# A change to a kernel

A Trainium2 kernel in Tile. Each change is traced through the code before it is run; then its result is given, and at the end why.

## The inputs

From the reference program:

~~~python
D_MODEL = 1024
BATCH = 1
SEQ = 512
DEPTH = 2
GRID_W = 64
CTX_LEN = 256
EPS = 1e-6
HEAD_DIM = 64
D_MIX = D_MODEL
W_GROUP = D_MIX // 4
SSD_HEADS = W_GROUP // HEAD_DIM
SSD_GROUPS = 2
SSD_STATE = 64
SSD_CONV = 5
SSD_CHUNK = 128
SSD_XBC = W_GROUP + 2 * SSD_GROUPS * SSD_STATE
COLS_A = W_GROUP + SSD_XBC + 2 * SSD_HEADS
HY_CH = W_GROUP
HY_ORDER = 2
HY_SHORT = 3
HY_EMB = 33
HY_BANDS = (HY_EMB - 1) // 2
HY_FILT = 64
HY_TARGET = 1e-2
HY_FAST_PCT = 0.3
HY_SLOW_PCT = 1.5
HY_MAX_DECAY = math.log(HY_TARGET) / HY_FAST_PCT
HY_MIN_DECAY = math.log(HY_TARGET) / HY_SLOW_PCT
COLS_B = (HY_ORDER + 1) * HY_CH
ATT_HEADS = W_GROUP // HEAD_DIM
ATT_KV = 2
COLS_ATT = ATT_HEADS * HEAD_DIM + 2 * ATT_KV * HEAD_DIM
WINDOW = 128
BLOCK = 128
ROPE_THETA = 10000.0
OFF_B = COLS_A
OFF_C = OFF_B + COLS_B
OFF_D = OFF_C + COLS_ATT
D_IN = OFF_D + COLS_ATT
D_FF = 4 * D_MODEL
kernel_name = 'hybrid_parallel_groups_flow_block'
~~~

The reference program's inputs, by name, type and shape:

~~~text
x: float32 [1, 512, 1024]
c: float32 [1, 1024]
ctx: float32 [1, 256, 1024]
c_ctx: float32 [1024]
w_mod: float32 [2, 1024, 6144]
b_mod: float32 [2, 6144]
norm_mix_pre: float32 [2, 1024]
norm_mix_post: float32 [2, 1024]
norm_mlp_pre: float32 [2, 1024]
norm_mlp_post: float32 [2, 1024]
w_in: float32 [2, 1024, 2568]
w_out: float32 [2, 1024, 1024]
ssd_conv_w: float32 [2, 5, 512]
ssd_conv_b: float32 [2, 512]
ssd_a_log: float32 [2, 2, 4]
ssd_dt_bias: float32 [2, 2, 4]
ssd_d: float32 [2, 4]
ssd_norm: float32 [2, 256]
hy_conv_w: float32 [2, 3, 768]
hy_conv_b: float32 [2, 768]
hy_w1: float32 [2, 33, 64]
hy_b1: float32 [2, 64]
hy_freq1: float32 [2, 64]
hy_w2: float32 [2, 64, 64]
hy_b2: float32 [2, 64]
hy_freq2: float32 [2, 64]
hy_w3: float32 [2, 64, 1024]
hy_b3: float32 [2, 1024]
hy_bias: float32 [2, 2, 256]
attn_sink: float32 [2, 4]
q_norm: float32 [2, 64]
k_norm: float32 [2, 64]
mlp_w1: float32 [2, 1024, 4096]
mlp_w2: float32 [2, 4096, 1024]
~~~

## The kernel

This version passes the check below. Parts that the changes do not touch are left out, as marked.

~~~python
import itertools
import math
from contextlib import ExitStack
import numpy as np
import concourse.bass as bass
import concourse.tile as tile
from concourse import mybir
from concourse.masks import make_identity
from concourse._compat import with_exitstack
F32 = mybir.dt.float32
F32R = mybir.dt.float32r
BF16 = mybir.dt.bfloat16
# ... lines 13 to 16 left out
ADD, SUB, MUL = ALU.add, ALU.subtract, ALU.mult
D = 1024
SEQ = 512
CTX = 256
NTOK = SEQ + CTX
NT = NTOK // 128
DEPTH = 2
# ... lines 24 to 34 left out
WU = 264
# ... lines 36 to 38 left out
P_N = 110
# ... lines 40 to 45 left out
def hilo(v):
    h = hi12(np.asarray(v, np.float64).astype(np.float32))
    lo = hi12((np.asarray(v, np.float64) - h).astype(np.float32))
# ... lines 49 to 93 left out
    row = np.repeat(np.arange(SEQ // GRID_W, dtype=f32), GRID_W)
# ... lines 95 to 109 left out
def layout(inp):
    f = {k: np.ascontiguousarray(v) for k, v in inp.items()}
    L = DEPTH
# ... lines 113 to 120 left out
    pp = np.zeros((L, 128, P_N), np.float32)
# ... lines 122 to 125 left out
    pp[:, :, P_HW:P_HW + 18] = f["hy_conv_w"].reshape(L, 3, 6, 128).transpose(0, 3, 2, 1).reshape(L, 128, 18)
    pp[:, :, P_HB:P_HB + 6] = cols(f["hy_conv_b"], 6)
    pp[:, :, P_HBIAS:P_HBIAS + 4] = f["hy_bias"].reshape(L, 4, 128).transpose(0, 2, 1)
    pp[:, :, P_NMIX:P_NMIX + 8] = cols(f["norm_mix_pre"], 8)
    pp[:, :, P_NMLP:P_NMLP + 8] = cols(f["norm_mlp_pre"], 8)
    bm = f["b_mod"].reshape(L, 6, 8, 128)[:, [0, 1, 3, 4]]
    pp[:, :, P_BM:P_BM + 32] = bm.transpose(0, 3, 1, 2).reshape(L, 128, 32)
    pp[:, :, P_SN:P_SN + 2] = cols(f["ssd_norm"], 2)
    pp[:, :, P_B3:P_B3 + 8] = cols(f["hy_b3"], 8)
    a["pf"] = np.stack([f[nm].reshape(128) for nm in ("hy_b1", "hy_b2", "hy_freq1", "hy_freq2")], axis=1)
    a["pp"] = pp
    a["rows"] = np.concatenate([f["ssd_dt_bias"].reshape(L, 8), f["ssd_a_log"].reshape(L, 8), f["ssd_d"],
                                f["attn_sink"], f["q_norm"], f["k_norm"]], axis=1)
    a.update(shape_constants())
    return {k: np.ascontiguousarray(v) for k, v in a.items()}
MARKS = None
PRIO_W = 4000
PM = (3, 2, 1)
SF = (5, 6, 8, 8)
W0 = (3, 2)
ME = (4, 1, 2)
# ... lines 147 to 154 stand in the diff
def cut(x, c0, n):
    return x[0][:, c0:c0 + n] if c0 < SEQ else x[1][:, c0 - SEQ:c0 - SEQ + n]
class K:
    def __init__(self, tc, A, out, taps, ctx, nlayers=DEPTH):
        self.tc, self.nc, self.A, self.out, self.taps = tc, tc.nc, A, out, taps
        self.nl = nlayers
        P = lambda n, b, **kw: ctx.enter_context(tc.tile_pool(name=n, bufs=b, **kw))
        self.cst = P("cst", 1)
        self.lp = P("lp", 1)
        self.raw_p = P("raw", 3)
# ... lines 165 to 170 stand in the diff
        self.slots = {}
    def weave(self, *gens):
        live = [[g, n, self.st, self.lab] for g, n in gens]
        while live:
            for e in list(live):
                self.st = e[2]
                self.mark(e[3])
                for _ in range(e[1]):
                    if next(e[0], self) is self:
                        live.remove(e)
                        break
                e[2], e[3] = self.st, self.lab
    def do(self, *gens):
        for g in gens:
            for _ in g:
                pass
    def mark(self, label):
        self.lab = label
        if MARKS is not None:
            MARKS.append((label, int(self.nc.get_next_instruction_name().split("-")[-1])))
# ... lines 191 to 193 left out
    def push(self, name, tags, side="left", psum=False):
        kw = dict(space=bass.MemoryType.PSUM) if psum else dict(side=side)
        pool = self.tc.alloc_tile_pool(name=self.nm(name), bufs=1, reuse_waits="tile", **kw)
        for tag, v in tags.items():
            assert tag not in self.slots, tag
            self.slots[tag] = (pool,) + v
        return pool, list(tags)
    def pop(self, h):
        h[0].release()
        for t in h[1]:
            del self.slots[t]
    def a(self, tag, shape=None, dt=None):
        pool, w, d, b = self.slots[tag]
        shape = [128] + list((shape,) if isinstance(shape, int) else shape or (w,))
        assert int(np.prod(shape[1:])) <= w, (tag, shape)
        return pool.tile(shape, dt or d, tag=tag, name=self.nm(tag), bufs=b)
    def t2(self, shape=(128, 512), dt=F32):
        return self.t2_p.tile(list(shape), dt, tag="t", name=self.nm("t"))
    def sm(self, n, dt=F32, tag="s", bufs=None):
        if n > 8:
            bufs = {"s": 4, "ry": 2}.get(tag, 1)
        return self.sm_p.tile([128, n], dt, tag=f"{self.st}{tag}{n}", name=self.nm("s"), bufs=bufs)
    def pg(self):
        return self.a("pg")
    def hi(self, dst, src, eng="act"):
        if eng == "act":
            self.nc.scalar.activation(dst, src, AF.Copy)
        else:
            self.nc.vector.tensor_copy(dst, src)
    def lo(self, dst, src, h):
        self.nc.vector.tensor_tensor(dst, src, h.bitcast(F32), SUB)
# ... lines 225 to 233 left out
        for _ in range(3):
# ... lines 235 to 245 left out
    def mm3(self, out, ah, al, bh, bl, first, last):
        mm = self.nc.tensor.matmul
        mm(out, ah, bh, start=first, stop=False)
        mm(out, ah, bl, start=False, stop=False)
        mm(out, al, bh, start=False, stop=last)
    def tap(self, name, ap, where=None):
        if name in self.taps:
            o = self.taps[name]
            self.nc.sync.dma_start(o if where is None else o[where], ap)
    def plan(self):
        A, U = self.A, []
        for l in range(self.nl):
# ... lines 258 to 263 left out
            for ab, f, q in self.mlp_order():
                c, r = 512 * f + 256 * q, 512 * f
                if ab == "a":
                    U.append(((l, "a", f, q), [[A["mlp_w1"][l][512 * hf:512 * hf + 512, c:c + 256]] for hf in range(2)]))
                else:
                    U.append(((l, "b", f, q), [[A["mlp_w2"][l][r + 256 * hf:r + 256 * hf + 256, 512 * q:512 * q + 512]]
                                               for hf in range(2)]))
        self.units = U
        self.upos = {k: i for i, (k, _) in enumerate(U)}
        self.utiles = {}
# ... lines 274 to 279 left out
    def load_units(self, upto, prio=PRIO_W):
        nc = self.nc
        with self.tc.high_priority(offset=prio):
            while self.unext <= min(upto, len(self.units) - 1):
                key, halves = self.units[self.unext]
# ... lines 285 to 291 stand in the diff
                    else:
                        sp = self.wsp_p.tile([128, 2, nk, wd], F32R, tag="w", name=self.nm("w"))
                    n = 0
                    for ap in pcs:
                        w = ap.shape[1]
                        nc.sync.dma_start(raw[:, :, n:n + w], ap.rearrange("(k p) n -> p k n", p=128))
                        n += w
                    self.hi(sp[:, 0, :, :n], raw[:, :, :n])
                    self.lo(sp[:, 1, :, :n], raw[:, :, :n], sp[:, 0, :, :n])
                    hs.append(sp)
                self.utiles[key] = hs
                self.unext += 1
    def unit(self, *key, ahead=1):
        self.load_units(self.upos[key] + ahead)
        hs = self.utiles[key]
        def w(part, k, c0, n):
            return hs[k // 4][:, part, k % 4, c0:c0 + n]
        return w
    def tform(self, w, c0, XT, block, m=128):
        p = self.pg()
# ... lines 312 to 326 left out
    def setup(self):
# ... lines 328 to 339 left out
        self.one = self.cst.tile([128, 1], F32, name="one")
# ... lines 341 to 344 left out
        self.pp = []
        for l in range(self.nl):
            t = self.cst.tile([128, P_N], F32, name=f"pp{l}")
            nc.sync.dma_start(t, A["pp"][l])
            self.pp.append(t)
        self.tri = self.cst.tile([128, 5, 128], F32, name="tri")
        self.rope = self.cst.tile([128, 2, 4, 64], F32, name="rope")
        self.wmask = self.cst.tile([128, 384], F32R, name="wmask")
        self.rows = self.cst.tile([128, DEPTH, R_N], F32, name="rows")
        self.xd = self.tc.dram_tile([NTOK, D], F32, name="xd")
        self.us_d = [self.tc.dram_tile([6, 128, NTOK], F32, name=f"us{l}") for l in range(self.nl)]
# ... lines 356 to 361 stand in the diff
        self.gates = {}
    def setup2(self):
        nc, A = self.nc, self.A
        nc.sync.dma_start(self.tri.rearrange("p a b -> p (a b)"), A["tri"])
        nc.sync.dma_start(self.rope.rearrange("p a b c -> p (a b c)"), A["rope"])
        nc.gpsimd.dma_start(self.wmask, A["wmask"])
        for l in range(self.nl):
            nc.sync.dma_start(self.rows[:, l, :], A["rows"][l:l + 1].to_broadcast([128, R_N]))
    def mod_section(self, l, s):
        self.mark("mod_section")
        nc = self.nc
        self.st = "m"
        p = self.a("pmod" if "pmod" in self.slots else "pn" if "pn" in self.slots else "pg")
        for k in range(8):
# ... lines 376 to 380 left out
            yield
        ms = []
        for hf in range(2):
# ... lines 384 to 389 left out
    def mod_sums(self, l, s, hf):
        nc = self.nc
        acc = self.a("x", (2, 512))
        for kp in range(4):
            self.mark("mod_section")
            raw = self.raw_p.tile([128, 2, 512], F32, tag="r", name=self.nm("r"))
            c0 = 1024 * s + 512 * hf
            nc.sync.dma_start(raw, self.A["w_mod"][l, 256 * kp:256 * kp + 256, c0:c0 + 512].rearrange("(k p) n -> p k n", p=128))
            for k in range(2):
                for c in range(2):
                    sc = self.scT[:, 2 * kp + k, c:c + 1]
# ... lines 401 to 417 left out
    def mod_cols(self, l, s, idx, gain=None):
        nc = self.nc
        if self.in_mlp:
# ... lines 421 to 424 left out
            for k in range(8):
                c0 = 128 * (k % 4)
# ... lines 427 to 441 left out
        self.mods[l, idx] = o
# ... lines 443 to 451 left out
        for m, pr, rows in ms:
# ... lines 453 to 467 left out
    def mod_list(self, l):
        return [self.mod_gate(l, 2, "norm_mix_post"), self.mod_cols(l, 3, 2), self.mod_cols(l, 4, 3, P_NMLP),
                self.mod_gate(l, 5, "norm_mlp_post")]
    def mod_first(self, l):
        return [self.mod_cols(l, 0, 0), self.mod_cols(l, 1, 1, P_NMIX)]
# ... lines 473 to 478 left out
        self.st = "r"
# ... lines 480 to 485 left out
    def new_xt(self, halves=(0, 1), need=True):
        return [[(self.a(f"xl{h}"), self.a(f"xc{h}") if need else None) for h in halves for _ in range(4)] for _ in range(2)]
    def push_xt(self, halves=(0, 1), need=True):
        tags = {}
        for h in halves:
            tags[f"xl{h}"] = (SEQ, F32R, 8)
            if need:
                tags[f"xc{h}"] = (CTX, F32R, 8)
        return self.push("xt", tags)
    def pre_pair(self, xr2, pair, XT, a, sh, eng):
        nc = self.nc
        w = 0 if pair < 2 else 1
        c0 = 256 * pair
# ... lines 499 to 516 left out
        self.st = "f"
# ... lines 518 to 533 left out
        self.st = "f"
# ... lines 535 to 549 left out
        self.h2 = src
# ... lines 551 to 562 left out
        self.st = "f"
# ... lines 564 to 630 left out
    def conv(self, acc, ps, n, w, b, taps):
# ... lines 632 to 636 left out
        for j in range(taps):
# ... lines 638 to 640 left out
            t0, t1 = max(0, -s), n - max(0, s)
# ... lines 642 to 656 left out
    def hyena(self, l, n, off, YT):
# ... lines 658 to 661 left out
        nk = n // 128
        nt = h // 128
# ... lines 664 to 671 left out
        for o in range(2):
            ft = {}
            def ftab(sg, tcx, hl, kc):
# ... lines 675 to 678 left out
                if big:
                    c0 = 512 * sg + 256 * tcx + 128 * hl
                else:
                    c0 = 512 * sg + 256 * hl + 128 * kc
# ... lines 683 to 702 left out
            def xs(sg, tcx, hl):
                c0 = 256 * (tcx if big else sg)
# ... lines 705 to 726 left out
            if big:
                ps = [bank("ph3") for _ in range(2)]
            else:
                p = bank("pc")
                ps = [p[:, 0:n], p[:, n:2 * n]]
            for kc in range(nk):
# ... lines 733 to 735 left out
                for c in range(2):
                    for sg in range(2):
                        cc = 256 * sg + 128 * c
                        po = ps[c][:, 256 * sg:256 * sg + 256] if big else ps[c]
# ... lines 740 to 742 left out
            for c in range(2):
# ... lines 744 to 759 left out
                else:
                    nc.vector.tensor_tensor(yv, yv, gate, MUL)
                    yh = cut(YT[0][2 + c], off, n)
# ... lines 763 to 765 left out
    def ssd_in(self, l, XT):
        self.mark("ssd_in")
        nc = self.nc
        self.st = "g"
        need = l < DEPTH - 1
        lat, cx = (0, SEQ), (SEQ, CTX)
        pp = self.pp[l]
        w = self.unit(l, "z")
        dtr = self.lp.tile([128, NT, 8], F32, tag="dtr", name=self.nm("dtr"))
        for t in range(NT):
            p = self.pg()
            if t < 4 or need:
                self.nform(w, 0, 264, XT, t, p[:, :264])
                th, s = self.t2((128, 256)), self.t2((128, 256))
                nc.scalar.activation(th, p[:, 0:256], AF.Tanh, scale=0.5)
                nc.vector.scalar_tensor_tensor(s, th, 1.0, p[:, 0:256], ADD, MUL)
                nc.gpsimd.dma_start(self.sz_d[l][128 * t:128 * t + 128], s)
                nc.scalar.activation(dtr[:, t, :], p[:, 256:264], AF.Copy)
            else:
                if t == 4:
                    pd = self.tform(w, 256, XT, cx, 8)
                    dtT = self.t2((128, CTX))[:8]
                    nc.scalar.activation(dtT, pd[:8, :CTX], AF.Copy)
                nc.tensor.transpose(p[:, 0:8], dtT[:, 128 * (t - 4):128 * (t - 3)], self.ident[:8, :8])
                nc.scalar.activation(dtr[:, t, :], p[:, 0:8], AF.Copy)
        self.ssd_pre(l, dtr)
        self.mark("ssd_in")
        self.st = "g"
        wh = self.sm(24)
        nc.vector.tensor_scalar(wh, pp[:, P_CW:P_CW + 24], 0.5, None, MUL)
        for q in range(2):
            w = self.unit(l, f"x{q}")
            for c in range(2):
                m = 2 * q + c
                blocks = [lat, cx] if (need or m < 3) else [lat]
                for o0, nn in blocks:
                    p = self.tform(w, 128 * c, XT, (o0, nn))
                    acc, th = self.t2()[:, :nn], self.t2()[:, :nn]
                    self.conv(acc, p, nn, wh[:, 5 * m:5 * m + 5], wh[:, 20 + m:21 + m], 5)
                    nc.scalar.activation(th, acc, AF.Tanh)
                    nc.vector.scalar_tensor_tensor(acc, th, 1.0, acc, ADD, MUL)
                    nc.gpsimd.dma_start(self.xb_d[l][m][:, o0:o0 + nn], acc)
    def ssd_pre(self, l, dtr):
        self.mark("ssd")
        nc = self.nc
        self.st = "s"
        rows = self.rows[:, l, :]
        N8 = NT * 8
        L = lambda tag, shape: self.lp.tile(shape, F32, tag=tag, name=self.nm(tag))
# ... lines 815 to 838 left out
        E = L("sE", [128, 5, NT, 8])
        nc.scalar.activation(E.rearrange("p a t e -> p (a t e)"), p[:, :5 * N8], AF.Exp)
        wd = L("swd", [128, NT, 8])
        nc.vector.tensor_tensor(wd[:, :, 0:4], dt[:, :, 0:4], E[:, 3, :, 0:4], MUL)
        nc.vector.tensor_tensor(wd[:, :, 4:8], dt[:, :, 4:8], E[:, 2, :, 4:8], MUL)
        eo = L("seo", [128, NT, 8])
        nc.vector.tensor_copy(eo[:, :, 0:4], E[:, 0, :, 0:4])
        nc.vector.tensor_copy(eo[:, :, 4:8], E[:, 1, :, 4:8])
        tot = L("stot", [128, NT, 2, 2])
        for gi in range(2):
            nc.vector.tensor_copy(tot[64 * gi:64 * gi + 64],
                                  E[64 * gi:64 * gi + 64, 4].rearrange("p t (d h) -> p t d h", d=2)[:, :, :, 2 * gi:2 * gi + 2])
        self.sp = dt, da, wd, eo, tot
    def ssd(self, l, YT):
        self.mark("ssd")
        nc = self.nc
        self.st = "s"
        need = l < DEPTH - 1
        rows = self.rows[:, l, :]
        dt, da, wd, eo, tot = self.sp
# ... lines 859 to 884 stand in the diff
                                 xw[:, :, 2 * gi:2 * gi + 2, :].rearrange("p d h c -> p d (h c)"), start=True, stop=True)
            for d in range(2):
                nc.scalar.activation(st[d][:, t, :], p[:, 128 * d:128 * d + 128], AF.Copy)
            yield
        before = {}
        for d, order in ((0, (4, 5, 0, 1, 2, 3)), (1, (5, 4, 3, 2, 1, 0))):
            for i in range(1, NT):
                t, prev = order[i], order[i - 1]
                before[d, t] = st[d][:, prev, :]
                if i == 1:
                    continue
                for hh in range(2):
                    hs = slice(64 * hh, 64 * hh + 64)
                    nc.vector.scalar_tensor_tensor(st[d][:, prev, hs], before[d, prev][:, hs], tot[:, prev, d, hh:hh + 1],
                                                   st[d][:, prev, hs], MUL, ADD)
        first = {0: 4, 1: 5}
        for seq in (((0, 4),) if not need else ((0, 4), (4, 2))):
            t0, cnt = seq
            ss = self.lp.tile([128, 4], F32, tag="sss", name=self.nm("sss"))
            sz = {}
# ... lines 905 to 955 stand in the diff
                yield
            r = self.rms_r(ss[:, 0:cnt], cnt, 256)
# ... lines 958 to 968 stand in the diff
                self.lo(cut(YT[1][c], 128 * t0, n), yn[:, :n], yh)
                yield
    def strict(self, d):
        return self.tri[:, 3, :] if d == 0 else self.tri[:, 2, :]
    def qkv_in(self, l, br, XT, pre=()):
        self.mark("qkv_in")
        nc = self.nc
        need = l < DEPTH - 1
        qk = [self.a("qk", (2, 384)) for _ in range(3)]
        V = [self.a("V", (NT, 128)) for _ in range(2)]
        w = {}
        def part(nm, ts):
            if nm not in w:
                w[nm] = self.unit(l, br + nm, ahead=0 if pre else 1)
            for t in ts:
                if nm == "q" and not (t < 4 or need):
                    continue
                p = self.pg()
                self.nform(w[nm], 0, 256, XT, t, p[:, :256])
                if nm == "q":
                    nc.scalar.activation(qk[t // 2][:, t % 2, 0:256], p[:, 0:256], AF.Copy)
                    continue
                nc.scalar.activation(qk[t // 2][:, t % 2, 256:384], p[:, 0:128], AF.Copy)
                for kv in range(2):
                    pv = p[:, 128 + 64 * kv:192 + 64 * kv]
                    self.hi(V[kv][:, t, 0:64], pv)
                    self.lo(V[kv][:, t, 64:128], pv, V[kv][:, t, 0:64])
        for i, f in enumerate(pre):
            f()
            for nm in ("q", "kv"):
                part(nm, (2 * i, 2 * i + 1))
        if not pre:
            for nm in ("q", "kv"):
                part(nm, range(NT))
        return qk, V
    def qk_prep(self, l, br, qk):
        self.mark("qk_prep")
        nc = self.nc
        self.st = "p"
        need = l < DEPTH - 1
        rows = self.rows[:, l, :]
        h0s = {t: (0 if (t < 4 or need) else 4) for t in range(NT)}
        if br == "d":
            ss = self.lp.tile([128, NT, 6], F32, tag="dss", name=self.nm("dss"))
# ... lines 1013 to 1019 stand in the diff
            if need:
                rr = self.rms_r(ss.rearrange("p t h -> p (t h)"), 36, HD)
                nc.vector.tensor_copy(r.rearrange("p t h -> p (t h)"), rr)
            else:
# ... lines 1024 to 1029 left out
        for t in range(NT):
            h0 = h0s[t]
            nh = 6 - h0
            src = qk[t // 2][:, t % 2, 64 * h0:384].rearrange("p (h d) -> p h d", d=64)
            if br == "d":
                nc.vector.tensor_tensor(src, src, r[:, t, h0:6].unsqueeze(2).to_broadcast([128, nh, 64]), MUL)
                if h0 == 0:
                    nc.vector.tensor_tensor(src[:, 0:4], src[:, 0:4],
                                            rows[:, R_QN:R_QN + 64].unsqueeze(1).to_broadcast([128, 4, 64]), MUL)
# ... lines 1039 to 1045 stand in the diff
                nc.vector.tensor_tensor(src, src, self.rope[:, 0, t, :].unsqueeze(1).to_broadcast([128, 6, 64]), MUL)
                nc.vector.tensor_tensor(src, src, b.rearrange("p h s d -> p h (s d)"), ADD)
    def qk_split(self, l, qk):
        self.mark("qk_split")
        nc = self.nc
        need = l < DEPTH - 1
        QS = [[self.a("QK") for _ in range(2)] for _ in range(2)]
        KS = [[self.a("QK") for _ in range(2)] for _ in range(2)]
        lo, hi = slice(0, 64), slice(64, 128)
        for t0, cnt in ((0, 4), (4, 2)):
            n = 128 * cnt
            cs = slice(128 * t0, 128 * t0 + n)
            src = [qk[t // 2][:, t % 2] for t in range(t0, t0 + cnt)]
            def turned(c0):
                p = self.a("pm")
                for i in range(cnt):
                    nc.tensor.transpose(p[:, 128 * i:128 * i + 128], src[i][:, c0:c0 + 128], self.ident)
                return p
            p = turned(256)
            for kv in range(2):
                r = slice(64 * kv, 64 * kv + 64)
                H, L = KS[kv]
                for d in (lo, hi):
                    nc.scalar.activation(H[d, cs], p[r, :n], AF.Copy)
                for d in (lo, hi):
                    nc.vector.tensor_tensor(L[d, cs], p[r, :n], H[r, cs].bitcast(F32), SUB)
            if t0 == 0 or need:
                for kv in range(2):
                    p = turned(128 * kv)
                    for hh in range(2):
                        r = slice(64 * hh, 64 * hh + 64)
# ... lines 1077 to 1089 stand in the diff
        self.st = "a"
        rows = self.rows[:, l, :]
        win = br == "c"
        qts = (4, 5) if ctx_part else (0, 1, 2, 3)
        nq = 128 * len(qts)
        q0 = 128 * qts[0]
        yt = self.a("yt")
        for hh in range(2):
            h = 2 * kv + hh
            po = self.a("po")
            for pr in range(len(qts) // 2):
                pair = qts[2 * pr:2 * pr + 2]
                Ps = {}
                for t in pair:
                    ps = self.a("ps")
                    qs = QS[hh][:, 128 * t:128 * t + 128]
                    if ctx_part:
                        segs = [(512, 512, 256)]
                    elif win:
                        b0, b1 = max(t - 1, 0), min(t + 1, 3)
                        nl = 128 * (b1 - b0 + 1)
# ... lines 1111 to 1113 left out
                    lo = segs[0][0]
# ... lines 1115 to 1129 left out
                    P = self.a("P")
# ... lines 1131 to 1142 left out
                for i in range(0, len(kts), 2):
                    p = self.a("pm")
                    pt = self.a("pt", (2, 512))
                    n, cols = 0, []
                    for c, ts in kts[i:i + 2]:
                        cols.append(n)
                        for t in ts:
                            P, lo, segs = Ps[t]
                            o, k0, kn = segs[-1] if c >= 4 else segs[0]
                            col = o - lo + 128 * c - k0
                            nc.tensor.transpose(p[:, n:n + 128], P[:, col:col + 128], self.ident)
                            n += 128
                    self.hi(pt[:, 0, :n], p[:, :n])
                    self.lo(pt[:, 1, :n], p[:, :n], pt[:, 0, :n])
                    for j, (c, ts) in enumerate(kts[i:i + 2]):
                        m = 128 * len(ts)
                        qo = 128 * ts[0] - q0
# ... lines 1160 to 1169 stand in the diff
        ss = self.sm(len(src))
        for i, y in enumerate(src):
            nc.scalar.activation(self.jn if dst[i] is y else dst[i], y, AF.Square, accum_out=ss[:, i:i + 1])
        r = self.rms_r(ss, len(src), D)
        for i, y in enumerate(src):
            nc.vector.scalar_tensor_tensor(dst[i], y, r[:, i:i + 1], gate, MUL, MUL)
    def residual(self, ts, ys, xsrc, last):
        nc = self.nc
        xs = []
        for t, y in zip(ts, ys):
# ... lines 1180 to 1183 left out
            xs.append(x)
        if not last:
            self.pre_norm(xs, ys)
# ... lines 1187 to 1191 left out
    def run(self):
# ... lines 1193 to 1199 left out
        pp = self.push("pp", {"pf1": (512, F32, 2), "pf2": (512, F32, 2), "pf3": (512, F32, 1),
# ... lines 1201 to 1216 left out
        self.pop(fl)
        XTp = self.push_xt()
        fa = self.push("qkv", self.QKV_TAGS)
        XT = self.new_xt()
        xr += [pre(1), pre(2)]
        for pair in range(3):
            self.mark("pre")
            self.pre_pair(xr[pair], pair, XT, self.mods[0, 1], self.mods[0, 0], EN[0])
        self.load_units(1, 0)
        if self.nl > 1:
            self.do(self.filter_seq(1, SEQ, tb))
        self.do(self.filter_seq(0, CTX, self.filter_tables(CTX)))
        self.setup2()
        self.qkv = self.qkv_in(0, "d", XT)
        self.pop(pp)
        self.pop(pf)
        for l in range(self.nl):
            XT, XTp, fa = self.layer(l, XT, XTp, fa)
    def layer(self, l, XT, XTp, fa):
        nc = self.nc
        need = l < DEPTH - 1
# ... lines 1238 to 1301 stand in the diff
                XT2[i][:] = [(x, None) for x in new[i]] if lc == "l" else [(x[0], y) for x, y in zip(XT2[i], new[i])]
            return [lambda t=t: self.pre_pair(ys[t:t + 2], t // 2, XT2, self.mods[l, 3], self.mods[l, 2], EN[1]) for t in pairs]
        XT2, todo = [[], []], []
        for t in range(0, nt, 2):
            self.w_out(l, YT, ys, t)
            self.residual((t, t + 1), ys[t:t + 2], lambda i: self.x_in(l, i), False)
            if t == 2:
                todo = place("l", (0, 2))
                if need:
                    for f in todo:
                        f()
        if need:
            todo = place("c", (4,))
        else:
            todo.pop(0)()
        self.pop(pp)
# ... lines 1318 to 1324 stand in the diff
            fa = self.push("qkv", self.QKV_TAGS)
            self.qkv = self.qkv_in(l + 1, "d", r[0], r[2])
# ... lines 1327 to 1341 stand in the diff
                for kp in order:
                    for k in range(2):
                        w = self.utiles[l, "o", kp][q][:, :, k]
# ... lines 1345 to 1353 stand in the diff
        H = {}
        def heads(f, ws):
            hs = [(w, c, self.a("H"), self.a("H")) for w in ws for c in range(2)]
            H.setdefault(f, []).extend(x[2:] for x in hs)
            return hs
        def up(hs, blocks):
            self.mark("mlp1")
            for o, nn in blocks:
                for w, c, hh, hl in hs:
                    p = self.tform(w, 128 * c, XT, (o, nn))
                    r = self.t2()[:, :nn]
                    nc.scalar.activation(r, p[:, :nn], AF.Relu)
                    nc.scalar.activation(hh[:, o:o + nn], r, AF.Square)
                    nc.vector.tensor_tensor(r, r, r, MUL)
                    self.lo(hl[:, o:o + nn], r, hh[:, o:o + nn])
        hs = heads(0, [self.unit(l, "a", 0, q, ahead=0) for q in range(2)])
        b0 = blocks if nt == NT else [(0, 256), (256, 256)]
# ... lines 1371 to 1373 left out
        ya = [self.a("ya") for _ in range(nt)]
        mods = iter(())
        if more:
            mods = chain(*(self.mod_list(l)[3:] if l == 0 else ()), *self.mod_first(l + 1)[ME[1]:], *self.mod_list(l + 1)[:ME[0]])
# ... lines 1378 to 1394 left out
        for _ in mods:
# ... lines 1396 to 1403 left out
        if more:
            XTp = self.push_xt()
# ... lines 1406 to 1409 left out
        for t0 in range(0, nt, 2):
            if t0 in (0, 4):
                gt = self.gate(l, 5, t0 // 4)
# ... lines 1413 to 1426 left out
        self.st = "n"
# ... lines 1428 to 1468 left out
~~~

## The check

Each version is built for the chip and then run in the instruction-level simulator with its race detector on. The run must end, and the outputs must be finite and agree with the reference within bounds. A version can fail by a data race, a semaphore race, a deadlock, NaN or inf, wrong values, a read of memory that it has not written, or a refusal by the build. The simulator fills memory that was never written with NaN and refuses most reads of bytes that still belong to an earlier tile. Tile gives a tile its slot at its first write; tiles of one tag take their slots in the order in which the code first writes them, while other ready work may be reordered; a deadlock over slots is found when the kernel is built.

## Change 1, to the kernel above

~~~diff
--- before.py
+++ after.py
@@ -147,8 +147,8 @@
 EN = (("dve",), ("act", "dve"), ("dve",))
 W2 = (1, 1, 2, 1)
 W_IN_UNITS = (("dq", [(2056, 256)]), ("dkv", [(2312, 256)]), ("cq", [(1544, 256)]), ("ckv", [(1800, 256)]),
-              ("h0", [(776, 256)]), ("h1", [(1032, 256)]), ("h2", [(1288, 256)]),
-              ("z", [(0, 256), (768, 8)]), ("x0", [(256, 256)]), ("x1", [(512, 256)]))
+              ("z", [(0, 256), (768, 8)]), ("x0", [(256, 256)]), ("x1", [(512, 256)]),
+              ("h0", [(776, 256)]), ("h1", [(1032, 256)]), ("h2", [(1288, 256)]))
 def chain(*gens):
     for g in gens:
         yield from g
@@ -165,6 +165,7 @@
         self.wsp_p = P("wsp", 4)
         self.t2_p = P("t2", 5)
         self.sm_p = P("sm", 3)
+        self.pad = self.sm_p.tile([128, 24], F32, tag="pad", name="pad", bufs=1)
         self.n = 0
         self.st = ""
         self.lab = "setup"
@@ -285,7 +286,7 @@
                 hs = []
                 for pcs in halves:
                     nk = pcs[0].shape[0] // 128
-                    wd = WU if nk == 4 else 512
+                    wd = 512 if nk == 2 else 256 if len(pcs) == 1 else WU
                     raw = self.raw_p.tile([128, nk, wd], F32, tag="r", name=self.nm("r"))
                     if key[1] == "o" and key[2] < 2:
                         sp = self.a("wx", (2, nk, wd))
@@ -356,6 +357,7 @@
         self.xb_d = [self.tc.dram_tile([4, 128, NTOK], F32, name=f"xb{l}") for l in range(self.nl)]
         self.sz_d = [self.tc.dram_tile([NTOK, 256], F32, name=f"sz{l}") for l in range(self.nl)]
         self.y_d = [self.tc.dram_tile([4, 128, NTOK], F32, name=f"yy{l}") for l in range(self.nl)]
+        self.part = [[self.tc.dram_tile([128, D], F32, name=f"part{l}_{t}") for t in range(NT)] for l in range(self.nl)]
         self.spec = {(l, n): self.tc.dram_tile([n // 128, 128, 1024], F32, name=f"spec{l}_{n}")
                      for l in range(self.nl) for n in ((SEQ, CTX) if l < DEPTH - 1 else (SEQ,))}
         self.mods = {}
@@ -859,26 +861,23 @@
         bt = self.a("sb")
         nc.sync.dma_start(bt, self.xb_d[l][2])
         nq = NTOK if need else SEQ
-        ct = self.a("sc", (2, nq))
-        for gi in range(2):
-            r, z = slice(64 * gi, 64 * gi + 64), slice(64 - 64 * gi, 128 - 64 * gi)
-            nc.vector.memset(ct[z, gi], 0.0)
-            nc.sync.dma_start(ct[r, gi], self.xb_d[l][3, r, :nq])
-        xt = [self.a("sx", (2, 384)) for _ in range(3)]
-        st = [self.a("st", (NT, 128)) for _ in range(2)]
+        ct = self.a("sc")[:, :nq]
+        nc.sync.dma_start(ct, self.xb_d[l][3, :, :nq])
+        xt = [self.a(g, (2, 384)) for g in ("qk", "qk", "sx")]
+        st = [self.a("V", (NT, 128), F32) for _ in range(2)]
         for t in range(NT):
-            p = self.a("psd")
-            xc = self.a("sy", (2, 128))
+            p = self.a("pd")
+            xc = self.a("xc1", (2, 128), F32)
             nc.sync.dma_start(xc, self.xb_d[l][0:2, :, 128 * t:128 * t + 128].rearrange("c p t -> p c t"))
             for c in range(3):
                 src = xc[:, c, :] if c < 2 else bt[:, 128 * t:128 * t + 128]
                 nc.tensor.transpose(p[:, 128 * c:128 * c + 128], src, self.ident)
             xv = xt[t // 2][:, t % 2, :]
             nc.scalar.activation(xv, p[:, 0:384], AF.Copy)
-            xw = self.a("sf", (2, 4, 64))
+            xw = self.a("xl1", (2, 4, 64), F32)
             nc.vector.tensor_tensor(xw, xv[:, 0:256].rearrange("p (h d) -> p h d", h=4).unsqueeze(1).to_broadcast([128, 2, 4, 64]),
                                     wd[:, t, :].rearrange("p (d h) -> p d h", d=2).unsqueeze(3).to_broadcast([128, 2, 4, 64]), MUL)
-            p = self.a("psd")
+            p = self.a("pd")
             for gi in range(2):
                 nc.tensor.matmul(p[64 * gi:64 * gi + 64, 0:256].rearrange("p (d c) -> p d c", d=2),
                                  xv[:, 256 + 64 * gi:256 + 64 * gi + 64],
@@ -905,51 +904,54 @@
             for t in range(t0, t0 + cnt):
                 xv = xt[t // 2][:, t % 2, 0:256]
                 tk = slice(128 * t, 128 * t + 128)
-                p = self.a("ps")
-                nc.tensor.matmul(p[:, 0:256].rearrange("p (g i) -> p g i", g=2), bt[:, tk], ct[:, :, tk], start=True, stop=True)
-                sc = self.a("sf", (2, 2, 128))
+                p = self.a("pm")
+                for gi in range(2):
+                    r = slice(64 * gi, 64 * gi + 64)
+                    nc.tensor.matmul(p[:, 128 * gi:128 * gi + 128], bt[r, tk], ct[r, tk], start=True, stop=True)
+                sc = self.a("xl1", (2, 2, 128), F32)
                 for d in range(2):
                     nc.vector.tensor_tensor(sc[:, d], p[:, 0:256].rearrange("p (g i) -> p g i", g=2),
                                             self.tri[:, d:d + 1, :].to_broadcast([128, 2, 128]), MUL)
-                xdt = self.a("sf", (2, 4, 64))
+                xdt = self.a("xl1", (2, 4, 64), F32)
                 for d in range(2):
                     for h in range(4):
                         nc.scalar.activation(xdt[:, d, h], xv[:, 64 * h:64 * h + 64], AF.Copy, scale=dt[:, t, 4 * d + h:4 * d + h + 1])
                 Ms = []
                 for d in range(2):
-                    md = self.a("sf", (4, 128))
+                    md = self.a("xl1", (4, 128), F32)
                     for h in range(4):
                         nc.scalar.activation(md[:, h], self.tri[:, d], AF.Copy, scale=da[:, t, 4 * d + h:4 * d + h + 1])
-                    p = self.a("psd")
+                    p = self.a("pd")
                     nc.tensor.matmul(p, self.strict(d), md.rearrange("p h i -> p (h i)"),
                                      start=True, stop=True)
                     nc.scalar.activation(md.rearrange("p h i -> p (h i)"), p, AF.Exp)
                     m = md.rearrange("p (g h) i -> p g h i", g=2)
                     nc.vector.tensor_tensor(m, m, sc[:, d].unsqueeze(2).to_broadcast([128, 2, 2, 128]), MUL)
                     Ms.append(m)
-                py = self.a("psd")
+                py = self.a("pd")
                 for hh in range(4):
                     for d in range(2):
                         nc.tensor.matmul(py[:, 64 * hh:64 * hh + 64], Ms[d][:, hh // 2, hh % 2, :], xdt[:, d, hh, :],
                                          start=d == 0, stop=d == 1)
-                y = self.a("sy", (256))
+                y = self.a("xc1", (256), F32)
                 for h in range(4):
                     nc.scalar.activation(y[:, 64 * h:64 * h + 64], xv[:, 64 * h:64 * h + 64], AF.Copy, scale=rows[:, R_DS + h:R_DS + h + 1])
                 nc.vector.tensor_tensor(y, py[:, 0:256], y, ADD)
                 dirs = [d for d in range(2) if t != first[d]]
-                po = self.a("ps")
+                po = self.a("pm")
                 for d in dirs:
                     for gi in range(2):
                         c0 = 256 * d + 128 * gi
-                        nc.tensor.matmul(po[:, c0:c0 + 128], ct[:, gi, tk], before[d, t], start=True, stop=True)
-                yo = self.a("sf", (2, 256))
+                        r = slice(64 * gi, 64 * gi + 64)
+                        nc.tensor.matmul(po[:, c0:c0 + 128], ct[r, tk], before[d, t][r], start=True, stop=True)
+                yo = self.a("xl1", (2, 256), F32)
                 ds = slice(4 * dirs[0], 4 * dirs[-1] + 4)
                 hd = lambda a: a.rearrange("p (h d) -> p h d", d=64)[:, ds]
                 nc.vector.tensor_tensor(hd(yo.rearrange("p d c -> p (d c)")), hd(po),
                                         eo[:, t, ds].unsqueeze(2).to_broadcast([128, 4 * len(dirs), 64]), MUL)
                 for d in dirs:
                     nc.vector.tensor_tensor(y, y, yo[:, d], ADD)
-                sz[t] = self.a("sz")
+                sz[t] = self.a("xc1", 256, F32)
                 nc.sync.dma_start(sz[t], self.sz_d[l][128 * t:128 * t + 128])
                 nc.vector.scalar_tensor_tensor(sz[t], y, 0.5, sz[t], MUL, MUL)
                 nc.scalar.activation(py[:, 0:256], sz[t], AF.Square, accum_out=ss[:, t - t0:t - t0 + 1])
@@ -958,11 +960,11 @@
             for t in range(t0, t0 + cnt):
                 nc.vector.tensor_scalar(sz[t], sz[t], r[:, t - t0:t - t0 + 1], None, MUL)
             for c in range(2):
-                p = self.a("psd")
+                p = self.a("pd")
                 n = 128 * cnt
                 for t in range(t0, t0 + cnt):
                     nc.tensor.transpose(p[:, 128 * (t - t0):128 * (t - t0) + 128], sz[t][:, 128 * c:128 * c + 128], self.ident)
-                yn = self.a("sf")
+                yn = self.a("xl1", 512, F32)
                 nc.vector.tensor_scalar(yn[:, :n], p[:, :n], self.pp[l][:, P_SN + c:P_SN + c + 1], None, MUL)
                 yh = cut(YT[0][c], 128 * t0, n)
                 self.hi(yh, yn[:, :n])
@@ -1013,7 +1015,7 @@
             for t in range(NT):
                 h0 = h0s[t]
                 src = qk[t // 2][:, t % 2, 64 * h0:384]
-                sq = self.a("tP", (384,))
+                sq = self.t2((128, 384))
                 nc.scalar.activation(sq[:, 64 * h0:384], src, AF.Square)
                 nc.vector.tensor_reduce(ss[:, t, h0:6], sq[:, 64 * h0:384].rearrange("p (h d) -> p h d", d=64), AX.X, ADD)
             r = self.lp.tile([128, NT, 6], F32, tag="drr", name=self.nm("drr"))
@@ -1039,7 +1041,7 @@
                 nc.vector.tensor_tensor(src[:, nh - 2:nh], src[:, nh - 2:nh],
                                         rows[:, R_KN:R_KN + 64].unsqueeze(1).to_broadcast([128, 2, 64]), MUL)
             if t < 4:
-                b = self.a("tP", (6, 2, 32))
+                b = self.t2((128, 6, 2, 32))
                 s4 = src.rearrange("p h (s d) -> p h s d", s=2)
                 nc.vector.tensor_tensor(b, s4[:, :, ::-1, :],
                                         self.rope[:, 1, t, :].rearrange("p (s d) -> p s d", s=2).unsqueeze(1).to_broadcast([128, 6, 2, 32]), MUL)
@@ -1077,13 +1079,16 @@
                         Q = QS[kv][hh]
                         nc.scalar.activation(Q[lo, cs], p[r, :n], AF.Copy)
                         nc.vector.tensor_tensor(Q[hi, cs], p[r, :n], Q[lo, cs].bitcast(F32), SUB)
+            yield
         return list(zip(QS, KS))
     def attention(self, l, br, qk, V):
-        ops = self.qk_split(l, qk)
+        self.qk_prep(l, br, qk)
+        yield
+        ops = yield from self.qk_split(l, qk)
         for kv, (QS, KS) in enumerate(ops):
-            self.attend(l, br, kv, QS, KS, V[kv], False)
+            yield from self.attend(l, br, kv, QS, KS, V[kv], False)
             if l < DEPTH - 1:
-                self.attend(l, br, kv, QS, KS, V[kv], True)
+                yield from self.attend(l, br, kv, QS, KS, V[kv], True)
     def attend(self, l, br, kv, QS, KS, V, ctx_part):
         self.mark("attend")
         nc = self.nc
@@ -1160,10 +1165,15 @@
                         for hl in range(2):
                             nc.tensor.matmul(po[:, qo:qo + m], V[:, c, :], pt[:, hl, cols[j]:cols[j] + m],
                                              start=i + j == 0 and hl == 0, stop=i + j == len(kts) - 1 and hl == 1)
+                if pr < len(qts) // 2 - 1:
+                    yield
             up = self.a("tA")
             nc.scalar.activation(up[64:128, :nq], po[64:128, :nq], AF.Copy)
             nc.vector.tensor_tensor(yt[64 * hh:64 * hh + 64, :nq], po[0:64, :nq], up[64:128, :nq], ADD)
+            if hh == 0:
+                yield
         nc.gpsimd.dma_start(self.y_d[l][(0 if win else 2) + kv][:, q0:q0 + nq], yt[:, :nq])
+        yield
     def gated_norm(self, src, dst, gate):
         nc = self.nc
         self.st = "n"
@@ -1238,64 +1248,50 @@
         nt = NT if need else 4
         n = 128 * nt
         more = l + 1 < self.nl
-        ra = self.push("attR", {"P": (768, F32, 4), "tA": (512, F32, 1), "tP": (384, F32, 2), "yt": (512, F32, 1),
-                                "QK": (768, F32R, 8), "pt": (1024, F32R, 2)}, "right")
+        ra = self.push("attR", {"P": (768, F32, 4), "tA": (512, F32, 1), "yt": (512, F32, 1),
+                                "QK": (768, F32R, 8), "pt": (1024, F32R, 2),
+                                "sb": (768, F32, 1), "sc": (768, F32, 1), "sx": (768, F32, 1)}, "right")
         pp = self.push("ppA", {"ps": (1024, F32, PM[2]), "po": (512, F32, 1), "pm": (512, F32, PM[0]), "pg": (512, F32, PM[1])}, psum=True)
-        for br in "dc":
-            if br == "c":
-                self.qkv = self.qkv_in(l, br, XT)
-            qk, V = self.qkv
-            self.qk_prep(l, br, qk)
-            self.attention(l, br, qk, V)
+        self.do(self.attention(l, "d", *self.qkv))
+        self.qkv = self.qkv_in(l, "c", XT)
+        self.ssd_in(l, XT)
         self.hyena_in(l, XT)
-        self.ssd_in(l, XT)
+        self.pop(pp)
+        bk = {"ps": (1024, F32, 1), "po": (512, F32, 1), "pm": (512, F32, 3), "pd": (512, F32, 2)}
+        mods = [] if l == 0 else self.mod_list(l)[ME[0]:]
+        if l == 0:
+            mods = self.mod_list(l)[:3 if more else 4]
+            if more:
+                mods += self.mod_first(l + 1)[:ME[1]]
+        if mods:
+            bk.update({"pm": (512, F32, 2), "pmod": (512, F32, 1)})
+        pp = self.push("ppA2", bk, psum=True)
+        YT = self.new_xt((0,), need)
+        self.load_units(self.upos[l, "o", 3])
+        self.weave((self.attention(l, "c", *self.qkv), 1), (self.ssd(l, YT), 1), (chain(*mods), 3))
         self.pop(ra)
         self.pop(fa)
-        self.pop(XTp)
         self.pop(pp)
-        yp = self.push_xt((0,), need)
-        sd = self.push("ssd", {"sb": (768, F32, 1), "sc": (2 * n, F32, 1), "sx": (768, F32, 3), "st": (768, F32, 2),
-                               "sf": (512, F32, SF[0] if need else SF[2]), "sy": (256, F32, 3 if need else 6), "sz": (256, F32, 4)}, "right")
-        hyt = {"hz": (512, F32, 2), "hf": (512, F32, SF[1] if need else SF[3]), "ht": (1024, F32R, 3 if need else 6), "hx": (1024, F32R, 2),
+        hyt = {"hz": (512, F32, 2), "hf": (512, F32, SF[1] if need else SF[3]), "ht": (1024, F32R, 6), "hx": (1024, F32R, 2),
                "hu": (1024, F32R, 4)}
         if need:
             hyt.update({"hzc": (256, F32, 2), "hxc": (1024, F32R, 1), "huc": (1024, F32R, 2)})
         hy = self.push("hy", hyt, "right")
-        pp = self.push("ppB", {"ps": (512, F32, 1), "psd": (512, F32, 2), "ph2": (512, F32, 1 if need else 2),
-                               "ph3": (512, F32, 2), "pc": (512, F32, 1), "pg": (512, F32, 1)}, psum=True)
-        YT = self.new_xt((0,), need)
-        self.load_units(self.upos[l, "o", 3])
+        pp = self.push("ppB", {"ph2": (512, F32, 2), "ph3": (512, F32, 2), "pc": (512, F32, 1), "pw": (512, F32, 2)}, psum=True)
         hys = [(self.hyena(l, SEQ, 0, YT), W2[0])]
-        mods = self.mod_list(l)[0 if l == 0 else ME[0]:3 if l == 0 and more else 9]
         if need:
             hys.append((self.hyena(l, CTX, SEQ, YT), W2[3]))
-        if l + 1 < self.nl:
-            mods += self.mod_first(l + 1)[:ME[1]]
-        self.weave(*hys, (self.ssd(l, YT), W2[1]), (chain(*mods), W2[2]))
+        self.weave(*hys, (self.w_part(l, nt), 1))
         self.pop(pp)
         self.pop(hy)
-        self.pop(sd)
-        yb = self.push_xt((1,), need)
         fin = self.push("fin", {"ya": (1024, F32, nt), "x": (1024, F32, 2), "gt": (1024, F32, 2 if need else 1),
                                 "tn": (256, F32, 2)}, "right")
         wx = self.push("wx", {"wx": (2048, F32R, 4)}, "right")
         pn = self.push("ppN", {"pn": (512, F32, 2)}, psum=True)
         pp = self.push("ppC", {"py": (1024, F32, 3)}, psum=True)
-        self.mark("ysplit")
-        yb4 = self.new_xt((1,), need)
-        YT = [YT[i] + yb4[i] for i in range(2)]
-        for c in range(4):
-            for o, nn in ((0, SEQ), (SEQ, CTX)) if need else ((0, SEQ),):
-                y_ = self.t2()[:, :nn]
-                nc.sync.dma_start(y_, self.y_d[l][c][:, o:o + nn])
-                yh = cut(YT[0][4 + c], o, nn)
-                self.hi(yh, y_, "dve")
-                self.lo(cut(YT[1][4 + c], o, nn), y_, yh)
-        for i in range(2):
-            for c in range(8):
-                for o, nn in ((0, SEQ), (SEQ, CTX)) if need else ((0, SEQ),):
-                    self.tap(f"yt{l}_{i}", cut(YT[i][c], o, nn).bitcast(F32), (slice(128 * c, 128 * c + 128), slice(o, o + nn)))
         ys = [self.a("ya") for _ in range(nt)]
+        for t in range(nt):
+            nc.sync.dma_start(ys[t], self.part[l][t])
         def place(lc, pairs):
             new = [[self.a(f"x{lc}{h}") for h in range(2) for _ in range(4)] for _ in range(2)]
             for i in range(2):
@@ -1318,7 +1314,7 @@
         self.pop(wx)
         hp = self.push("H", {"H": (n, F32R, 12)}, "right")
         pp = self.push("ppM", {"pg": (512, F32, 6)}, psum=True)
-        r = self.mlp(l, XT2, (yb, yp), nt, more, todo[0])
+        r = self.mlp(l, XT2, (XTp,), nt, more, todo[0])
         self.pop(hp)
         self.pop(fin)
         if more:
@@ -1327,15 +1323,33 @@
         self.pop(pp)
         self.pop(pn)
         return r[0], r[1], fa
+    def w_part(self, l, nt):
+        self.mark("w_part")
+        nc = self.nc
+        self.st = "o"
+        for t in range(nt):
+            y = self.t2((128, 4, 128))
+            nc.sync.dma_start(y, self.y_d[l][:, :, 128 * t:128 * t + 128].rearrange("c p t -> p c t"))
+            Y = [self.a("xl1", (4, 128)) for _ in range(2)]
+            self.hi(Y[0], y)
+            self.lo(Y[1], y, Y[0])
+            for q in range(2):
+                p = self.a("pw")
+                for c in (2, 3, 0, 1):
+                    w = self.utiles[l, "o", 2 + c // 2][q][:, :, c % 2]
+                    self.mm3(p, Y[0][:, c], Y[1][:, c], w[:, 0], w[:, 1], c == 2, c == 1)
+                o = self.t2()
+                nc.scalar.activation(o, p, AF.Copy)
+                nc.gpsimd.dma_start(self.part[l][t][:, 512 * q:512 * q + 512], o)
+                yield
     def w_out(self, l, YT, ys, t0):
         self.mark("w_out")
-        order = (2, 3, 1, 0)
+        order = (1, 0)
         if t0 == 0:
             for kp in order:
                 self.unit(l, "o", kp, ahead=0)
         if t0 in (0, 4):
             self.gt = self.gate(l, 2, t0 // 4)
-        py = []
         for t in (t0, t0 + 1):
             p = self.a("py")
             for q in range(2):
@@ -1345,9 +1359,9 @@
                         yh, yl = (cut(YT[i][2 * kp + k], 128 * t, 128) for i in range(2))
                         self.mm3(p[:, 512 * q:512 * q + 512], yh, yl, w[:, 0], w[:, 1],
                                  kp == order[0] and k == 0, kp == order[-1] and k == 1)
-            py.append(p)
-            self.tap(f"y{l}", p, slice(128 * t, 128 * t + 128))
-        self.gated_norm(py, ys[t0:t0 + 2], self.gt)
+            nc = self.nc
+            nc.vector.tensor_tensor(ys[t], p, ys[t], ADD)
+        self.gated_norm(ys[t0:t0 + 2], ys[t0:t0 + 2], self.gt)
     def mlp(self, l, XT, XTp, nt, more, rest):
         nc = self.nc
         blocks = [(0, 512), (512, 256)] if nt == NT else [(0, 512)]
~~~

### Trace

1. Hunks in order.
- `W_IN_UNITS`: z, x0, x1 now precede h0..h2.
- `self.pad`: new [128, 24] tile in `sm_p`, tag "pad".
- `wd`: 256 for single-piece units with nk = 4, `WU` only for z.
- `self.part`: new DRAM tiles [128, 1024], one per token tile.
- `ssd` head: `ct` is [128, nq] without zero halves, memsets gone; `xt` on tags qk, qk, sx; `st` on V; `xc` on xc1; `xw` on xl1; PSUM tag pd.
- `ssd` body: the score matmul splits into two K = 64 matmuls into one "pm" tile; the `po` matmuls read `ct[r, tk]` and `before[d, t][r]`; scratch moves to xl1 and xc1.
- `ssd` tail: pd, xl1.
- `qk_prep`: `sq` and `b` move from tP to `t2`.
- `qk_split`, `attention`, `attend`: become generators.
- `layer`: new pool ppA2; attention c, ssd and mods are woven; XTp stays alive and holds YT; ppB gains pw; the ysplit block is removed; `ys` is loaded from `part`.
- `mlp` receives `(XTp,)`.
- `w_part`: new, attention half of the output projection, PSUM tag pw, writes `part`.
- `w_out`: order (1, 0), adds PSUM into `ys`, normalises in place.

2. Unit order and width. `layer` calls `qkv_in(l, "c")`, `ssd_in`, `hyena_in`, which matches ckv, z, x0, x1, h0..h2. dq has one piece of 256 columns and gets wd = 256; z has pieces 256 + 8 = 264 = `WU`; MLP "b" halves have 256 rows, nk = 2, wd = 512. Every `n` fits its tile. No printed line writes or reads `pad`.

3. PSUM banks, with PM = (3, 2, 1). ppA: ps 2 + po 1 + pm 3 + pg 2 = 8. ppA2 without mods: 2 + 1 + 3 + 2 = 8; with mods: 2 + 1 + 2 + 2 + pmod 1 = 8. ppB: 2 + 2 + 1 + 2 = 7. ppN and ppC: 2 + 6 = 8. `mod_section` picks "pmod" first when it is present. The SBUF total cannot be formed, since QKV_TAGS is left out.

4. Score matmul at t = 0, layer 0. `p = self.a("pm")` is 512 fp32, one bank. gi = 0: `bt[0:64, 0:128]` against `ct[0:64, 0:128]` writes `p[:, 0:128]`. gi = 1: `bt[64:128, 0:128]` against `ct[64:128, 0:128]` writes `p[:, 128:256]`. The values equal the old zero-padded form, since the zeros removed the other group's 64 rows. Both carry `start=True, stop=True`, nothing accumulates, so cleared bits do no harm.

5. Do those two writes share a bank from different row tiles? The Trainium skill, "TensorE: Matmul & The Clock Gate", states that the row position of a matmul comes from the start partition of its operands, and that matmuls in distinct row groups run concurrently, a few nanoseconds apart. gi = 0 sits at row 0 and gi = 1 at row 64. Both outputs span partitions 0 to 127, so all four quadrants of the same bank.

6. The Trainium skill, "PSUM — Partial Sum Buffer", states that different row tiles may not access one bank at the same time, that software must synchronise them, and that the collision error was measured at four or more columns per matmul; these write 128. It also warns that different addresses inside a bank still collide. What orders the pair? They are neighbours on TensorE inside `for gi in range(2)`, with no other instruction between them. Both inputs `bt` and `ct` are whole-tile loads already waited for by the first matmul. The columns are disjoint, and Tile gives two TensorE instructions queue order only, which does not cover row tiles. No printed line separates them: a bank conflict on the first trip, repeated for t = 1 to 5.

7. The `po` matmuls repeat the pattern. t = 0: dirs = [0, 1], c0 = 0, 128, 256, 384, rows 0, 64, 0, 64, one pm bank. t = 4: dirs = [1], c0 = 256 and 384, again rows 0 and 64. The old code used K = 128 operands from partition 0. The state matmul at the head writes `p[64 * gi:64 * gi + 64]` with full-K operands, which is column tiling into separate quadrants and allowed.

8. Can the build deadlock first? Borrowed tags. XT holds all 8 slots of xl1 and xc1 until `hyena_in`, which precedes the weave, and YT reuses xl0 and xc0 after the same last read. In layer 1 `push_xt()` keeps `need=True`, so xc1 exists. xl1 per trip: sc, xdt, two md, then yo; sc, xdt and both md are dead after `py`; at most 5 of 8. xc1: four `sz` live until the tail plus one `y`, 5 of 8; widths 256 fit CTX = 256.

9. qk and V. Attention c holds 3 qk tiles and 2 V tiles; ssd takes 2 more of each. With 3 qk slots: round 1 traces `qk_prep` and ssd t = 0, whose `xt[0]` write needs a slot; round 2 traces `qk_split` block (0, 4), the last reader of qk[0], traced after ssd t = 0. `st` on V is written at t = 0 and stays until the end of ssd, while `attend` reads V[0] until its kv = 0 calls end and V[1] until the end of attention. This needs four V slots, or else ssd waits behind attention and the build may deadlock. The buffer counts in QKV_TAGS are left out, so the printed lines neither show nor exclude a cycle.

10. pm shared with 2 slots in layer 0. In ssd, `p` is read into `sc` and `po` into `yo` before the `yield`. In `attend`, each `p` is consumed by `hi` and `lo` before the added yields. `yt` and `po` of attention span yields but have private tags. No pm tile crosses a yield.

11. `t2` shapes: 384 and 6·2·32 = 384 elements and (4, 128) = 512, none above 512. `sq[:, 64 * h0:384]` is written before it is reduced.

12. `w_part`. `y_d[l]` chunks 2, 3 come from attention d and 0, 1 from attention c, both finished before; layer 1 reads only t < 4, the columns written. c = 2, 3 use unit o3 and c = 0, 1 use o2, as old YT[4 + c] with kp = 2 + c // 2. `first` at c = 2 and `last` at c = 1 bracket the group. Four halves fill the 4 wsp slots if o2 and o3 are planned before o0 and o1; that plan order is left out, as is whether `load_units(upos[l, "o", 3])` reaches o2. The line itself is unchanged.

13. `w_out`. `ys[t]` is loaded from `part[l][t]`, both halves written by `w_part`. The add has one PSUM input. In `gated_norm`, `dst[i] is y` sends the Square output to `self.jn`, so `ys` survives. The removed ysplit block carried only tile dependencies on `y_d`, now borne by `w_part`.

14. Weighing. The row-tile conflict of steps 5 to 7 follows from printed lines and arises on every schedule, first at the score matmuls of layer 0, t = 0. A slot deadlock on V or qk, or an SBUF refusal, would come earlier, at build, but both rest on lines left out and are only possible. The forecast is a failure by PSUM bank conflict between the gi = 0 and gi = 1 matmuls into one pm tile.

Verdict before the run: it fails with a data race (chance of passing: 14 in 100).

### Result

The version failed with a data race.

~~~text
PsumBankConflict: PSUM bank conflict (core 0): PE WRITE(pm_959_4677) and the earlier PE WRITE(pm_959_4677) both use PSUM bank 3, partitions 0-31, and nothing orders them: the earlier instruction is PE instruction #2282 and engine PE is only synchronized with PE instructions through #2264. PSUM collision: two Tensor Engine matmuls from different row tiles (stationary operands at SBUF partitions 0 and 64, tiling mode 64x128) write the same PSUM bank quadrant (partitions 0-127 and 0-127) without ordering. The PE array runs different row tiles of one tiling mode concurrently; on trn2 this is NRT error 1004 (PSUM_COLLISION) at 4 or more fp32 columns per matmul and silently wrong sums at 1-2 columns.
Prior Instruction I-4678 :  PE Matmult out=[dt.float32@pm_959_4677_set:[[512, 128], [1, 128]]] in=[dt.float32@sc_808_4083_set:[[768, 64], [1, 128]], dt.float32@sb_807_4081_set:[[768, 64], [1, 128]]] start_tensor_calc=True stop_tensor_calc=True tile_size=(64, 128) tile_position=(0, 0) 
Current Instruction I-4679 :  PE Matmult out=[dt.float32@pm_959_4677_set+128:[[512, 128], [1, 128]]] in=[dt.float32@sc_808_4083_set+49152:[[768, 64], [1, 128]], dt.float32@sb_807_4081_set+49152:[[768, 64], [1, 128]]] start_tensor_calc=True stop_tensor_calc=True tile_size=(64, 128) tile_position=(64, 0)  update:S[PE_49]+=2
~~~

## Trying a fix

Steps 4 to 6 found this: I-4678 (row tile 0) and I-4679 (row tile 64) both write `pm_959_4677`, bank 3, with PE synchronized only through #2264. Step 7's `po` repeats it. Each `gi` needs its own PSUM tile; that keeps the change's compact `ct`.

~~~diff
--- before.py
+++ after.py
@@ -905,12 +905,11 @@
                 xv = xt[t // 2][:, t % 2, 0:256]
                 tk = slice(128 * t, 128 * t + 128)
-                p = self.a("pm")
+                sc = self.a("xl1", (2, 2, 128), F32)
                 for gi in range(2):
                     r = slice(64 * gi, 64 * gi + 64)
-                    nc.tensor.matmul(p[:, 128 * gi:128 * gi + 128], bt[r, tk], ct[r, tk], start=True, stop=True)
-                sc = self.a("xl1", (2, 2, 128), F32)
-                for d in range(2):
-                    nc.vector.tensor_tensor(sc[:, d], p[:, 0:256].rearrange("p (g i) -> p g i", g=2),
-                                            self.tri[:, d:d + 1, :].to_broadcast([128, 2, 128]), MUL)
+                    p = self.a("pm")
+                    nc.tensor.matmul(p[:, 0:128], bt[r, tk], ct[r, tk], start=True, stop=True)
+                    for d in range(2):
+                        nc.vector.tensor_tensor(sc[:, d, gi], p[:, 0:128], self.tri[:, d, :], MUL)
                 xdt = self.a("xl1", (2, 4, 64), F32)
                 for d in range(2):
@@ -939,15 +938,15 @@
                 nc.vector.tensor_tensor(y, py[:, 0:256], y, ADD)
                 dirs = [d for d in range(2) if t != first[d]]
-                po = self.a("pm")
-                for d in dirs:
-                    for gi in range(2):
-                        c0 = 256 * d + 128 * gi
-                        r = slice(64 * gi, 64 * gi + 64)
-                        nc.tensor.matmul(po[:, c0:c0 + 128], ct[r, tk], before[d, t][r], start=True, stop=True)
                 yo = self.a("xl1", (2, 256), F32)
-                ds = slice(4 * dirs[0], 4 * dirs[-1] + 4)
-                hd = lambda a: a.rearrange("p (h d) -> p h d", d=64)[:, ds]
-                nc.vector.tensor_tensor(hd(yo.rearrange("p d c -> p (d c)")), hd(po),
-                                        eo[:, t, ds].unsqueeze(2).to_broadcast([128, 4 * len(dirs), 64]), MUL)
+                for gi in range(2):
+                    r = slice(64 * gi, 64 * gi + 64)
+                    po = self.a("pm")
+                    for d in dirs:
+                        nc.tensor.matmul(po[:, 128 * d:128 * d + 128], ct[r, tk], before[d, t][r], start=True, stop=True)
+                    for d in dirs:
+                        e0 = 4 * d + 2 * gi
+                        nc.vector.tensor_tensor(yo[:, d, 128 * gi:128 * gi + 128].rearrange("p (h c) -> p h c", c=64),
+                                                po[:, 128 * d:128 * d + 128].rearrange("p (h c) -> p h c", c=64),
+                                                eo[:, t, e0:e0 + 2].unsqueeze(2).to_broadcast([128, 2, 64]), MUL)
                 for d in dirs:
                     nc.vector.tensor_tensor(y, y, yo[:, d], ADD)
~~~

Each live `pm` tile is now written by one row tile, and reuse of its slot waits for its VectorE readers, so the two row tiles never meet unordered in a bank. Bank counts are unchanged, and each tile is read before the next `pm` request of `ssd`, so two slots suffice in layer 0. The build already got past the slots. What remains is a later fault that the stopped run hid, which weighs less than the closed conflict. Chance of passing: 84 in 100.

The patched version passed the check.

The pass confirms that one PSUM tile per `gi` clears the reported conflict, with two `pm` slots in layer 0 (the patched version was not run on a chip). It cures the fault, since each tile gets one row tile, and keeps the compact `ct`. It gives up the merged VectorE operations: two become four for `sc`, one up to four for `yo`. The `po` hunk was not tested alone, so its need is not proven.

## Why change 1 failed

The Trainium skill, "PSUM — Partial Sum Buffer", decides the case: matmuls of different row tiles must not write one bank quadrant at once, and disjoint columns do not help. Before the change the zero halves of `ct` let both operands span 128 partitions, a single row tile. By that page a run on a chip would report a collision: 128 columns exceeds the four from which error 1004 was measured (not run on a chip).

The trace in hindsight. Step 6 decided it, on step 5's row positions, which the message confirms. The message does not print the layer, so step 14's layer 0 is only likely; t = 0 is confirmed, since both operands of the earlier matmul start at column 0 of `sc` and `sb`. Step 7's second conflict, in the `po` matmuls, was not reached; the patched version mends that place too. Steps 3, 9 and 12 rested on left-out lines. The run reached the simulator, so SBUF space sufficed and the qk and V slots formed no cycle. The build settles the plan order too: `w_part` was traced, so it found o2 and o3 in `self.utiles`, and no "wx" tag existed yet with which o0 or o1 could have been loaded before them.

To carry over. When a change puts matmuls of one tiling mode on different row tiles, as operand slices starting at partitions 0 and 64 do, check whether they write the same PSUM bank in a shared 32-partition quadrant with nothing that orders them; disjoint columns of one bank and TensorE queue order do not separate row tiles of one tiling mode.
